# A change to a kernel

A Trainium2 kernel in raw Bass. Each change is traced through the code before it is run; then its result is given, and at the end why.

## The inputs

From the reference program:

~~~python
D_MODEL = 2048
BATCH = 1
SEQ = 256
DEPTH = 1
CTX_LEN = 256
GRID_W = 64
N_MOD = 6
HG_WIDTH = D_MODEL // 2
HG_DK = 128
HG_HEADS = HG_WIDTH // HG_DK
HG_DV = HG_WIDTH // HG_HEADS
HG_CHUNK = 64
HEAD_DIM = 128
ATT_WIDTH = D_MODEL // 2
ATT_HEADS = ATT_WIDTH // HEAD_DIM
ATT_KV_HEADS = ATT_HEADS // 4
ATT_GROUP = ATT_HEADS // ATT_KV_HEADS
KV_WIDTH = ATT_KV_HEADS * HEAD_DIM
WINDOW = 128
ATT_BLOCK = 128
ROPE_THETA = 10000.0
D_FF = 256 * ((8 * D_MODEL // 3 + 255) // 256)
CONV_W = 3
EPS = 1e-6
PROJ_SIZES = (HG_WIDTH, HG_WIDTH, HG_WIDTH, HG_WIDTH, HG_WIDTH, ATT_WIDTH, KV_WIDTH, KV_WIDTH, D_MODEL, D_MODEL)
PROJ_TOTAL = sum(PROJ_SIZES)
F32 = jnp.float32
DEPTH_2 = 2
CHUNK = 64
Q_BLOCK = 128
ROPE_THETA_2 = 500000.0
NORM_EPS = 1e-6
NEG_INF = -1e30
PLE_DIM = 256
A_HEADS = 6
A_Q_RANK = 384
A_KV_RANK = 256
A_NOPE = 128
A_ROPE = 64
A_V = 128
A_WIDTH = A_HEADS * A_V
B_HEADS = 5
B_WIDTH = B_HEADS * HEAD_DIM
IDX_HEADS = 8
IDX_DIM = 64
TOPK_MAX = 256
C_QK = 64
def setup_inputs(seed=0):
    out = dict(first_inputs(seed))
    for name, value in second_inputs(seed + 1).items():
        if name != "x":
            out[name + "_2"] = value
    return out
def setup_inputs(seed=0):
    import zlib
    import numpy as np
    out = dict(_drawn_inputs(seed))
    spreads = {}
    factors = {'b_ada': 3.333,
     'hgrn_lower_bounds': 8.0,
     'q_norm_g': 7.763,
     'k_norm_g': 8.0,
     'attn_sink': 8.0,
     'conv_b': 8.0,
     'norm_g_2': 4.572,
     'q_norm_g_2': 8.0,
     'kv_norm_g_2': 8.0,
     'lam_q1_2': 4.286,
     'lam_k1_2': 8.0,
     'lam_q2_2': 3.212,
     'lam_k2_2': 8.0,
     'subln_g_2': 8.0,
     'final_g_2': 2.789}
    for name, (base, spread) in spreads.items():
        noise = np.random.default_rng([zlib.crc32(name.encode()), seed]).standard_normal(out[name].shape)
        drawn = base * np.exp(spread * noise) if base else spread * noise
        out[name] = __import__('jax').numpy.asarray(drawn.astype(out[name].dtype))
    for name, factor in factors.items():
        out[name] = (out[name] * factor).astype(out[name].dtype)
    return out
~~~

## The kernel

This version passes the check below. Parts that the changes do not touch are left out, as marked.

~~~python
from contextlib import ExitStack
import numpy as np
import concourse.bass as bass
from concourse import mybir
F32 = mybir.dt.float32
F32R = mybir.dt.float32r
I32 = mybir.dt.int32
ALU = mybir.AluOpType
ACT = mybir.ActivationFunctionType
AX = mybir.AxisListType
P = 128
D = 2048
T = 256
NB = T // P
# ... lines 15 to 23 left out
HG, HEADS1, CHUNK = 1024, 8, 64
# ... lines 25 to 82 left out
def program(nc, stream, x, ctx, bounds, k1, k2, cols, rows, rows2, pos, p_t, w_idx, w_uq, w_ukv, w_ple, final_g,
            out):
    with ExitStack() as stack:
        def sem(name):
            return stack.enter_context(nc.semaphore(name))
# ... lines 88 to 124 left out
        bound = sb(over, "bound", [P, 2, 2 * HG])
        logf = sb(over, "logf", [P, NB, 2 * HG])
# ... lines 127 to 154 left out
        z_f = sb(over_f, "z_f", [P, NB, 3 * HG])
# ... lines 156 to 158 left out
        hg_tmp = sb(over, "hg_tmp", [P, HG])
# ... lines 160 to 181 left out
        aff2 = sb(over_y, "aff2", [P, 2, 2, T])
        over_y.close()
        ffn = sb(over, "ffn", [P, NB, D])
        ff_a = sb(over, "ff_a", [P, NB, NW])
        ff_u = sb(over, "ff_u", [P, NB, NW])
        ff_c = sb(over, "ff_c", [P, 4, T])
        ff_h = sb(over, "ff_h", [P, 4, T])
        ff_w = sb(over, "ff_w", [P, 16])
        over.close()
        over = ExitStack()
        angle = sb(over, "angle", [P, 4, NB, 56])
        lam_tmp = sb(over, "lam_tmp", [P, DEPTH_2 * 2, 64])
        over.close()
        mix_s = sb(stack, "mix_s", [P, 2, NK])
        mix_p = sb(stack, "mix_p", [P, 2, NK])
        mix_p2 = sb(stack, "mix_p2", [P, 2, NK])
        mix_pt = sb(stack, "mix_pt", [P, 3, P])
        twice = sb(stack, "twice", [P, NB, 2, 2, 64])
        twice_t = sb(stack, "twice_t", [P, 2, T])
        wi = sb(stack, "wi", [P, KT, HI])
        wi_part = sb(stack, "wi_part", [P, KT, 2 * HI], F32R)
        idx_t = sb(stack, "idx_t", [2 * HI, T])
        idx_w = sb(stack, "idx_w", [P, NB, HI])
        score = sb(stack, "score", [P, NK])
        best = sb(stack, "best", [P, NB, 8])
        pt = sb(stack, "pt", [P, 2, T])
        row2 = sb(stack, "row2", [P, ROWS2_W])
        pos_f = sb(stack, "pos_f", [P, NB])
        pos_i = sb(stack, "pos_i", [P, NB], I32)
        over = ExitStack()
        un = sb(over, "un", [P, NB, D])
        aff3 = sb(over, "aff3", [P, 2, 2, T])
        over.close()
        over = ExitStack()
        ple = sb(over, "ple", [P, 2, D])
        pg_sig = sb(over, "pg_sig", [P, 2, NB, NW])
        pg_tmp = sb(over, "pg_tmp", [P, 2, NB, NW])
        over.close()
        over = ExitStack()
        last_g = sb(over, "last_g", [P, D])
        last = sb(over, "last", [P, NB, D])
        over.close()
        z2 = sb(stack, "z2", [P, NB, Z2])
        def part1(name):
            return const1[:, K1[name][0]:K1[name][1]]
        def part2(name):
            return const2[:, K2[name][0]:K2[name][1]]
        def vec(name):
            return col[:, COLS[name][0]:COLS[name][1]]
        def each(name):
            return row[:, ROWS[name][0]:ROWS[name][1]]
        def wide(ap, n):
            return ap.unsqueeze(2).broadcast_to([P, ap.shape[1], n])
        def over_heads(ap, n):
            return ap.unsqueeze(1).broadcast_to([P, n, ap.shape[1]])
        def heads(ap, n):
            return ap.rearrange("p (h e) -> p h e", h=n)
        mix_pts = (mix_pt, heads(mix_p2[:, 0], 3))
        ident = part2("ident")
        causal = part2("causal")
        scan = [part1("scan")[:, n * P:(n + 1) * P] for n in range(6)]
        after = [part1("after")[:, n * P:(n + 1) * P] for n in range(2)]
        units = [(hf, d, bi, bi if d == 0 else 1 - bi) for hf in range(2) for d in range(2) for bi in range(NB)]
        sums = [(d, b, hf) for d in range(2) for b in range(NB) for hf in range(2)]
        scored = [(hd, b) for hd in range(HEADS1) for b in range(NB)]
        landed = [sem(f"landed{r}") for r in range(RING)]
        hi_ready = sem("hi_ready")
        split = sem("split")
        used = sem("used")
        acc_empty = [sem(f"acc_empty{s}") for s in range(2)]
        work_full = [sem(f"work_full{b}") for b in range(4)]
        work_empty = [sem(f"work_empty{b}") for b in range(4)]
        turn_hi = sem("turn_hi")
        ms_ready = sem("ms_ready")
        root_ready = sem("root_ready")
        sq_ready = sem("sq_ready")
        sq_used = sem("sq_used")
        const_in, x_here, row_in, const1_in = sem("const_in"), sem("x_here"), sem("row_in"), sem("const1_in")
        cols_full = [sem(f"cols_full{s}") for s in range(2)]
        cols_used = [sem(f"cols_used{s}") for s in range(2)]
# ... lines 262 to 268 stand in the diff
        qk_ready, att_neg, att_exp, att_prob, att_hi = (
            sem("qk_ready"), sem("att_neg"), sem("att_exp"), sem("att_prob"), sem("att_hi"))
        att_done, h_in = sem("att_done"), sem("h_in")
        y_ready, h_ready, normed_ready = sem("y_ready"), sem("h_ready"), sem("normed_ready")
        ff_conv, ff_silu, ff_mul, ff_hi, ff_lo = (
            sem("ff_conv"), sem("ff_silu"), sem("ff_mul"), sem("ff_hi"), sem("ff_lo"))
        rows2_in, angle_ready, lam_sum = sem("rows2_in"), sem("angle_ready"), sem("lam_sum")
        rope_ready, lam_exp = sem("rope_ready"), sem("lam_exp")
        uq_in, idx_in, ple_in, last_in, out_done = (
            sem("uq_in"), sem("idx_in"), sem("ple_in"), sem("last_in"), sem("out_done"))
        ffn_done, un_ready, idx_hi, idx_split = sem("ffn_done"), sem("un_ready"), sem("idx_hi"), sem("idx_split")
        c_scaled, c_turned, a_roped = sem("c_scaled"), sem("c_turned"), sem("a_roped")
        b_roped, idx_rel, mix_neg, mix_exp = sem("b_roped"), sem("idx_rel"), sem("mix_neg"), sem("mix_exp")
        pair_ready, gate_silu, mixed = sem("pair_ready"), sem("gate_silu"), sem("mixed")
        c_neg, c_exp = sem("c_neg"), sem("c_exp")
        turned_in, pg_done, last_ready = sem("turned_in"), sem("pg_done"), sem("last_ready")
        block = stack.enter_context(nc.Block())
        @block.sync
        def _(sp):
            def step(i):
                for j in range(UNIT):
                    src = stream[i * UNIT + j]
                    sp.wait_ge(split, i * UNIT + j + 1)
                    sp.dma_start(raw[:, j % RING].rearrange("p k n -> p (k n)"), src).then_inc(landed[j % RING], 16)
            repeat(sp, 0, STEPS, step)
        @block.gpsimd
        def _(pool):
            pool.dma_start(col[:], cols).then_inc(const_in, 16)
            pool.dma_start(const2[:], k2).then_inc(const_in, 16)
            pool.dma_start(x_in[:, 0], x).then_inc(x_here, 16)
            pool.dma_start(x_in[:, 1], ctx).then_inc(x_here, 16)
            pool.dma_start(row[:], rows.partition_broadcast(P)).then_inc(row_in, 16)
# ... lines 301 to 306 stand in the diff
            pool.dma_start(row2[:], rows2.partition_broadcast(P)).then_inc(rows2_in, 16)
            pool.dma_start(pos_i[:], pos).then_inc(rows2_in, 16)
            for l in range(DEPTH_2):
                if l:
                    pool.wait_ge(h_ready, 2 * l + 1)
                pool.dma_start(wi[:], w_idx[l]).then_inc(idx_in, 16)
                pool.dma_start(uq[:], w_uq[l]).then_inc(uq_in, 16)
                pool.dma_start(ukv[:], w_ukv[l]).then_inc(uq_in, 16)
                pool.wait_ge(turned_in, l + 1)
                pool.dma_start(ple[:], w_ple[l]).then_inc(ple_in, 16)
                pool.dma_start(pt[:], p_t[l]).then_inc(ple_in, 16)
            pool.wait_ge(pg_done, DEPTH_2 * 4)
            pool.dma_start(last_g[:], final_g.partition_broadcast(P)).then_inc(last_in, 16)
            pool.wait_ge(last_ready, 1)
            pool.dma_start(out, last[:]).then_inc(out_done, 16)
            pool.wait_ge(out_done, 16)
        @block.tensor
        def _(pe):
            at = Place()
            pe.sem_inc(used, RING)
            def transpose(to, of):
                return pe.transpose(to, of, ident)
            def begin(bank):
                pe.wait_ge(work_empty[bank], at.take(bank))
            def half_unit(hu, slot, hi, lo, kt, bank, start, stop, more=()):
                pe.wait_ge(split, hu + RING + 1)
                for kk in range(2):
                    for hi_, lo_, bank_ in ((hi, lo, bank), *more):
                        for b in range(NB):
                            to = acc[:, bank_ + b, :]
                            own = hi_[:, kt + kk, b * P:(b + 1) * P]
                            rest = lo_[:, kt + kk, b * P:(b + 1) * P]
                            pe.matmul(to, own, w_hi[:, slot, kk], start=start and kk == 0, stop=False)
                            pe.matmul(to, own, w_lo[:, slot, kk], start=False, stop=False)
                            mm = pe.matmul(to, rest, w_hi[:, slot, kk], start=False, stop=stop and kk == 1)
                mm.then_inc(used, 1)
            def product(hu, hi, lo, s, item, n=UNIT, kt=0, slot=0, behind=None):
                pe.wait_ge(acc_empty[s], 2 * item + 2)
                for j in range(n):
                    half_unit(hu + j, (slot + j) % RING, hi, lo, kt + 2 * j, 2 * s, j == 0, j == n - 1)
                    if behind:
                        behind(j)
            def pairs(n, hi, lo, behind=None, source=None, pieces=None):
                hu0, (n0, n1) = at.hu, at.items
                def pair(i, first=False):
                    for s, first_item in ((0, n0), (1, n1)):
                        def piece(j):
                            at_j = i * 2 * UNIT + s * UNIT + j
                            if at_j in pieces:
                                pieces[at_j]()
                        after_ = piece if pieces else None
                        if first and s == 0:
                            first_product(hu0, hi, lo, s, n0, source, after_)
                        else:
                            product(i * (2 * UNIT) + (hu0 + s * UNIT), hi, lo, s, i + first_item, behind=after_)
                        if behind:
                            behind(i, s)
                if source:
                    pair(0, True)
                if pieces:
                    for i in range(1 if source else 0, n):
                        pair(i)
                else:
                    repeat(pe, 1 if source else 0, n, pair)
                at.hu += n * 2 * UNIT
                at.items = [n0 + n, n1 + n]
            def ada_product(hu, s, item, js):
                for j in js:
                    if j == 0:
                        pe.wait_ge(acc_empty[s], item * 2 + 2)
                    pe.wait_ge(split, hu + (j + RING + 1))
                    for kk in range(2):
                        for w in (w_hi, w_lo):
                            mm = pe.matmul(acc[0:4, 2 * s, :], cond[:, 2 * j + kk, :], w[:, j % RING, kk],
                                           start=j + kk == 0 and w is w_hi,
                                           stop=j == UNIT - 1 and kk == 1 and w is w_lo)
                    mm.then_inc(used, 1)
            def ada_pick(s, item, turn_):
                pe.wait_ge(acc_empty[s], item * 2 + 4)
                pe.wait_ge(cols_used[s], turn_ + 1)
# ... lines 387 to 445 left out
            def log_sum(n):
                d, b, hf = sums[n]
                if n == 0:
                    pe.wait_ge(const1_in, 16)
                    pe.wait_ge(log_f, 1)
                begin(n % 4)
                cut = slice(d * HG + hf * NW, d * HG + (hf + 1) * NW)
# ... lines 453 to 456 left out
            def final_state(n):
# ... lines 458 to 460 left out
                for hh in range(4):
                    for b in range(NB):
                        at0 = hf * NW + hh * P
                        mm = pe.matmul(work[:, n, hh * P:(hh + 1) * P], z_f[:, b, d * HG + at0:d * HG + at0 + P],
                                       z_f[:, b, Z_V + at0:Z_V + at0 + P], start=b == 0, stop=b == NB - 1)
                mm.then_inc(work_full[n], 1)
            def decays():
                pe.wait_ge(log_f, 2)
                begin(3)
                for d in range(2):
                    for hd in range(HEADS1):
                        for b in range(NB):
                            o = (d * HEADS1 + hd) * 4 + 2 * b
                            mm = pe.matmul(work[:, 3, o:o + 2], logf[:, b, d * HG + hd * P:d * HG + (hd + 1) * P],
# ... lines 475 to 487 left out
            def scans(u):
                hf, d, bi, b = units[u]
                lf = logf[:, b, d * HG + hf * NW:d * HG + (hf + 1) * NW]
# ... lines 491 to 822 left out
        def _(act):
# ... lines 824 to 885 left out
                for kk in range(2):
                    k = 2 * g + kk
                    of = work[:, m % 4, kk * T:(kk + 1) * T]
                    if shift is None:
                        act.activation(tmp[:, m % 2, kk], of, ACT.Identity, scale=scale[:, k:k + 1])
                    else:
                        act.activation(tmp[:, m % 2, kk], of, ACT.Identity, scale=scale[:, k:k + 1], bias=shift(k))
                act.drain()
                copy(hi[:, 2 * g:2 * g + 2, :], tmp[:, m % 2]).then_inc(turn_hi, 1)
            def along(j, group, half=False):
                if half:
                    gs = range(RING, UNIT) if j == RING - 1 else ()
                else:
                    gs = range(RING) if j == RING - 1 else (j,) if RING <= j < UNIT else ()
                for g in gs:
                    group(g)
            def ahead():
                for j in range(RING):
                    high(at.hu, j)
            def root(n):
                act.wait_ge(ms_ready, at.norm())
                act.activation(rstd[:, 0:n], stat[:, 0:n], ACT.Sqrt).then_inc(root_ready, 1)
            def square_sums(sources, junk_):
                for n, src in enumerate(sources):
                    if n:
                        act.drain()
                    ins = act.activation(junk_(n), src, ACT.Square, accum_out=stat[:, n:n + 1])
                ins.then_inc(sq_ready, 1)
            act.wait_ge(const_in, 32)
            act.activation(cond_f[:], vec("cond").rearrange("p (k c) -> p k c", c=2), ACT.Silu).then_inc(cond_hi, 1)
            act.wait_ge(cond_hi, 1)
            copy(cond[:, :, 0:2], cond_f[:]).then_inc(cond_hi, 1)
            def row_squares(m):
                act.wait_ge(x_here, 32)
                if m:
                    act.drain()
                ins = act.activation(junk[:], x_in[:, m // NB, m % NB], ACT.Square, accum_out=stat[:, m:m + 1])
                if m == 2 * NB - 1:
                    ins.then_inc(sq_ready, 1)
            pieces = {17 + 2 * m: lambda m=m: row_squares(m) for m in range(2 * NB)}
            pieces[28] = lambda: root(2 * NB)
            ada(ADA_FIRST // 2, pieces)
            ahead()
            act.wait_ge(mod_ready, 1)
            def turned_both(m):
                n = m % 2
                turned_scaled(m // 2, m, (a1_hi, a2_hi)[n], aff, scale_col[:, n, :], lambda k: mod[:, k, n:n + 1])
            def along_both(j, group):
                for m in range(8) if j == RING - 1 else (2 * j, 2 * j + 1) if RING <= j < UNIT else ():
                    group(m)
            hu0, at.hu = at.hu, at.hu + SHARED_STEPS * UNIT
            def read_shared(i):
                item_done(i * UNIT + (hu0 + UNIT))
                copy(z[:, 0, bass.ds(i * NW, NW)], acc[:, 0, :]).then_inc(acc_empty[0], 1)
                if isinstance(i, int) and i == SHARED_STEPS - 1:
                    copy(z_kv[:, 0, :], acc[:, 2, :]).then_inc(acc_empty[1], 1)
                else:
                    copy(z_f[:, 0, bass.ds(i * NW, NW)], acc[:, 2, :]).then_inc(acc_empty[1], 1)
            def shared(i, first=False):
                for j in range(UNIT):
                    if not (first and j < RING):
                        high(i * UNIT + hu0, j)
                    if first:
                        along_both(j, turned_both)
                    if j == RING - 2 and not first:
                        read_shared(i - 1)
            shared(0, True)
            repeat(act, 1, SHARED_STEPS, shared)
            read_shared(SHARED_STEPS - 1)
            at.items = [m + SHARED_STEPS for m in at.items]
            def read_alone(i, s):
                copy(z[:, 0, bass.ds(i * (2 * NW) + (SHARED_STEPS + s) * NW, NW)], acc[:, 2 * s, :]
                     ).then_inc(acc_empty[s], 1)
            def all_read():
                for s in range(2):
                    act.wait_ge(acc_empty[s], 2 * at.items[s] + 2)
            def sigmoid_f(zz):
                all_read()
                act.activation(zz[:, :, 0:2 * HG], zz[:, :, 0:2 * HG], ACT.Sigmoid).then_inc(sig_f, 1)
            def bound_exps():
# ... lines 966 to 975 stand in the diff
                act.activation(o_fwd[:, n % 2].rearrange("p h e -> p (h e)"), work[:, n % 4, :], ACT.Exp
                               ).then_inc(work_empty[n % 4], 1)
            def log_x():
                act.activation(logf[:], z[:, :, 0:2 * HG], ACT.Ln).then_inc(log_f, 1)
            def state_out(n):
                full(n)
                copy(state0[:, 4 * n:4 * n + 4, :], heads(work[:, n, :], 4)).then_inc(work_empty[n], 1)
            def decay_exp():
                full(3)
                act.activation(decay[:].rearrange("p h c -> p (h c)"), work[:, 3, 0:64], ACT.Exp
                               ).then_inc(work_empty[3], 1)
            def queries_silu():
# ... lines 988 to 994 stand in the diff
            pairs(ALONE_PAIRS, read_alone, pieces=pieces)
            all_read()
            rest_hu = at.hu
            def rest(p):
                for j in range(RING):
                    high(rest_hu + p * RING, j)
            def rest_rows(n):
                mod_rows(rest_hu + (n + 1) * UNIT, n % 2)
            def flat(ap):
                return ap.rearrange("p h e -> p (h e)")
            def grow():
                full(0)
                act.activation(flat(grown[:, 0]), work[:, 0, :], ACT.Exp)
                act.activation(flat(grown[:, 1]), work[:, 0, :], ACT.Exp, scale=-1.0).then_inc(work_empty[0], 1)
                full(1)
                act.activation(flat(grown[:, 2]), work[:, 1, :], ACT.Exp).then_inc(work_empty[1], 1)
                full(2)
                act.activation(flat(grown[:, 3]), work[:, 2, :], ACT.Exp).then_inc(work_empty[2], 1)
            grow()
            for u, (hf, d, bi, b) in enumerate(units):
                for g in range(2):
                    full(g)
                    copy(flat(grown_t[:, g]), work[:, g, :]).then_inc(work_empty[g], 1)
                at.take(2)
                for _ in range(2 - bi):
                    at.take(3)
                if u:
                    rest_rows(u - 1)
                rest(2 * u)
                if u + 1 < len(units):
                    grow()
                rest(2 * u + 1)
                at.take(0)
                at.take(1)
                if d == 0:
                    act.wait_ge(work_full[1], at.uses[1])
                    copy(flat(o_fwd[:, b]), work[:, 1, :]).then_inc(work_empty[1], 1)
            rest(2 * len(units))
            rest_rows(len(units) - 1)
            act.activation(z[:, :, Z_G:Z_G + HG], z[:, :, Z_G:Z_G + HG], ACT.Silu).then_inc(g_silu, 1)
            for b in range(NB):
                act.wait_ge(sq_used, b + 1)
                act.activation(hg_tmp[:], z[:, b, Z_Q:Z_Q + HG], ACT.Square).then_inc(sq_ready, 1)
            root(NB * HEADS1)
            for g in range(HEADS1 // 2):
                turned(g, a2_hi)
            for n in range(2 * NB):
                act.wait_ge(sq_used, 3 + n)
                b = n % NB
                if n < NB:
                    act.activation(att_tmp[:], z[:, b, Z_AK:Z_AK + 10 * P], ACT.Square).then_inc(sq_ready, 1)
                else:
                    act.activation(att_tmp[:, 0:KV1 * P], z_kv[:, b, KV1 * P:2 * KV1 * P], ACT.Square
                                   ).then_inc(sq_ready, 1)
            root(NB * (10 + KV1))
            for g in range(5):
                full(g % 4)
                to = att_k[:, :, 0:T] if g == 0 else att_q[:, 2 * g - 2:2 * g, :]
                copy(to, work[:, g % 4, :].rearrange("p (k t) -> p k t", k=2)).then_inc(work_empty[g % 4], 1)
            full(1)
            copy(att_k[:, :, T:2 * T], work[:, 1, :].rearrange("p (k t) -> p k t", k=2)).then_inc(work_empty[1], 1)
            def att_softmax(n):
                hd, b = scored[n]
                act.wait_ge(att_neg, n + 1)
                act.activation(att_p[:, n % 2], att_s[:, n % 2], ACT.Exp, bias=neg[:, n % 2, 0:1],
                               accum_out=total[:, n % 2, 0:1])
                act.activation(total[:, n % 2, 1:2], each("sink")[:, hd:hd + 1], ACT.Exp,
                               bias=neg[:, n % 2, 0:1]).then_inc(att_exp, 1)
            act.wait_ge(row_in, 16)
            for n in range(2):
                att_softmax(n)
            for n, (hd, b) in enumerate(scored):
                at.take(2 + n % 2)
                full(0)
                copy(att_pt[:, :, b * P:(b + 1) * P], heads(work[:, 0, :], 4)).then_inc(work_empty[0], 1)
                if n + 2 < len(scored):
                    att_softmax(n + 2)
                if b == NB - 1:
                    full(1)
                    copy(a2_hi[:, KT // 2 + hd, :], work[:, 1, 0:T]).then_inc(att_hi, 1)
# ... lines 1075 to 1274 left out
        def _(dve):
# ... lines 1276 to 1283 left out
            def tt(to, a, op, b):
                return dve.tensor_tensor(to, a, b, op)
# ... lines 1286 to 1291 left out
            def told(sem_):
                dve.drain().then_inc(sem_, 1)
# ... lines 1294 to 1329 left out
            def ada_add(k, s, turn_):
                dve.wait_ge(cols_full[s], turn_ + 1)
                tt(mod[:, bass.ds(k, 4), :], acc[:, 2 * s + 1, 0:8].rearrange("p (k c) -> p k c", c=2), ALU.add,
# ... lines 1333 to 1348 left out
                dve.wait_ge(turn_hi, at.turns)
                at.take(m % 4)
                of = work[:, m % 4, :].rearrange("p (k t) -> p k t", k=2) if tmp is None else tmp[:, m % 2]
                ks = slice(2 * g, 2 * g + 2)
                tt(lo[:, ks, :], of, ALU.subtract, hi[:, ks, :].bitcast(F32)).then_inc(work_empty[m % 4], 1)
            def along(j, group, half=False):
                if half:
                    gs = range(RING, UNIT) if j == RING - 1 else ()
                else:
                    gs = range(RING) if j == RING - 1 else (j,) if RING <= j < UNIT else ()
                for g in gs:
                    group(g)
            def ahead():
                for j in range(RING):
                    low(at.hu, j)
            def inverse_root(n, width):
                ts(stat[:, 0:n], stat[:, 0:n], 1.0 / width, ALU.mult, EPS, ALU.add).then_inc(ms_ready, 1)
                dve.wait_ge(root_ready, at.norm())
                dve.reciprocal(rstd[:, 0:n], rstd[:, 0:n])
                dve.drain()
            def squared():
                squares[0] += 1
                dve.wait_ge(sq_ready, squares[0])
            dve.wait_ge(cond_hi, 2)
            tt(cond[:, :, 2:4], cond_f[:], ALU.subtract, cond[:, :, 0:2].bitcast(F32)).then_inc(cond_ready, 1)
            def row_roots():
                squared()
                inverse_root(2 * NB, D)
            def row_scaled(m):
                cut = x_in[:, m // NB, m % NB]
                ts(cut, cut, rstd[:, m:m + 1], ALU.mult).then_inc(x_normed, 1)
            pieces = {32 + 2 * m: lambda m=m: row_scaled(m) for m in range(2 * NB)}
            pieces[27] = row_roots
            ada(ADA_FIRST // 2, pieces)
            dve.drain()
            for n in range(2):
                stt(scale_col[:, n, :], mod[:, KT:2 * KT, n], 1.0, ALU.add, ALU.mult, vec("norm1"))
            told(mod_ready)
            ahead()
            def turned_both(m):
                turned_low(m // 2, (a1_lo, a2_lo)[m % 2], (a1_hi, a2_hi)[m % 2], aff, m)
            def along_both(j, group):
                for m in range(8) if j == RING - 1 else (2 * j, 2 * j + 1) if RING <= j < UNIT else ():
                    group(m)
            hu0, at.hu = at.hu, at.hu + SHARED_STEPS * UNIT
            def read_shared(i):
                item_done(i * UNIT + (hu0 + UNIT))
                dve.tensor_copy(z[:, 1, bass.ds(i * NW, NW)], acc[:, 1, :]).then_inc(acc_empty[0], 1)
                if isinstance(i, int) and i == SHARED_STEPS - 1:
                    dve.tensor_copy(z_kv[:, 1, :], acc[:, 3, :]).then_inc(acc_empty[1], 1)
                else:
                    dve.tensor_copy(z_f[:, 1, bass.ds(i * NW, NW)], acc[:, 3, :]).then_inc(acc_empty[1], 1)
            def shared(i, first=False):
                for j in range(UNIT):
                    if not (first and j < RING):
                        low(i * UNIT + hu0, j)
                    if first:
                        along_both(j, turned_both)
                    if j == RING - 2 and not first:
                        read_shared(i - 1)
            shared(0, True)
            repeat(dve, 1, SHARED_STEPS, shared)
            read_shared(SHARED_STEPS - 1)
            at.items = [m + SHARED_STEPS for m in at.items]
            def read_alone(i, s):
                dve.tensor_copy(z[:, 1, bass.ds(i * (2 * NW) + (SHARED_STEPS + s) * NW, NW)], acc[:, 2 * s + 1, :]
                                ).then_inc(acc_empty[s], 1)
            def bound_maxima():
                dve.wait_ge(bound_in, 16)
                tt(logf[:, 0], bound[:, 0], ALU.max, bound[:, 1])
                dve.drain()
                tt(bound[:, 0], bound[:, 0], ALU.subtract, logf[:, 0])
            def bound_less():
                tt(bound[:, 1], bound[:, 1], ALU.subtract, logf[:, 0])
                told(bound_max)
            def bound_sums():
                dve.wait_ge(bound_exp, 1)
                tt(logf[:, 0], bound[:, 0], ALU.add, bound[:, 1])
                dve.drain()
                dve.reciprocal(logf[:, 1], logf[:, 0])
            def bounds_out():
                dve.drain()
# ... lines 1431 to 1448 stand in the diff
                ts(zz[:, :, 0:2 * HG], zz[:, :, 0:2 * HG], -1.0, ALU.mult, 1.0, ALU.add)
                dve.drain()
            def key_grown(n):
                d, b, hf = sums[n]
                read(n % 4)
# ... lines 1454 to 1461 stand in the diff
            for s in range(2):
                dve.wait_ge(acc_empty[s], 2 * at.items[s] + 2)
            for n in range(4):
                at.take(n)
            dve.wait_ge(q_silu, 1)
            read(3)
            rest_hu, rest_turn = at.hu, at.ada
            def rest(p):
                for j in range(RING):
                    low(rest_hu + p * RING, j)
            def rest_add(n):
                ada_add((ADA_FIRST + n) * 4, n % 2, rest_turn + n // 2)
            def grow(u):
                hf, d, bi, b = units[u]
                q_cut = heads(z[:, b, Z_Q + hf * NW:Z_Q + (hf + 1) * NW], 4)
                k_cut = heads(z[:, b, d * HG + hf * NW:d * HG + (hf + 1) * NW], 4)
                for g in range(3):
                    dve.wait_ge(work_empty[g], grow_use[g] + 1)
                for g, of in enumerate((q_cut, k_cut, q_cut, k_cut)):
                    ins = tt(grown[:, g], grown[:, g], ALU.mult, of)
                ins.then_inc(grown_ready, 1)
            grow_use = [at.take(g) for g in range(3)]
            grow(0)
            for u, (hf, d, bi, b) in enumerate(units):
                at.take(0)
                at.take(1)
                full(2)
                dve.tensor_copy(grown_t[:, 2], heads(work[:, 2, :], 4)).then_inc(work_empty[2], 1)
                hs = slice(d * HEADS1 + hf * 4, d * HEADS1 + hf * 4 + 4)
                before = state0[:, hs, :] if bi == 0 else state[:, 1]
                for n, c in enumerate(((0, 1) if d == 0 else (1, 0))[:2 - bi]):
                    tt(state[:, n], before, ALU.mult, wide(decay[:, hs, 2 * b + c], P))
                    dve.drain()
                    full(3)
                    tt(state[:, n], state[:, n], ALU.add, heads(work[:, 3, :], 4)).then_inc(work_empty[3], 1)
                    dve.drain()
                    before = state[:, 0]
                rest(2 * u)
                if u + 1 < len(units):
                    grow_use = [at.take(g) for g in range(3)]
                    grow(u + 1)
                if u:
                    rest_add(u - 1)
                full(0)
                dve.copy_predicated(intra[:, d], over_heads(scan[3 * d + 1], 4).bitcast(I32),
                                    heads(work[:, 0, :], 4)).then_inc(work_empty[0], 1)
                rest(2 * u + 1)
                at.take(1)
                if d == 1:
                    q_cut = heads(z[:, b, Z_Q + hf * NW:Z_Q + (hf + 1) * NW], 4)
                    dve.wait_ge(work_full[1], at.uses[1])
                    tt(q_cut, heads(work[:, 1, :], 4), ALU.add, o_fwd[:, b]).then_inc(work_empty[1], 1)
            rest(2 * len(units))
            told(sq_used)
            rest_add(len(units) - 1)
            for b in range(NB):
                squared()
                dve.tensor_reduce(stat[:, b * HEADS1:(b + 1) * HEADS1], heads(hg_tmp[:], HEADS1), AX.X, ALU.add
                                  ).then_inc(sq_used, 1)
            dve.drain()
            inverse_root(NB * HEADS1, P)
            dve.wait_ge(row_in, 16)
            o_cut = [z[:, b, Z_Q:Z_Q + HG] for b in range(NB)]
            for b in range(NB):
                tt(heads(o_cut[b], HEADS1), heads(o_cut[b], HEADS1), ALU.mult,
                   wide(rstd[:, b * HEADS1:(b + 1) * HEADS1], P))
            dve.drain()
            for b in range(NB):
                tt(heads(o_cut[b], HEADS1), heads(o_cut[b], HEADS1), ALU.mult, over_heads(each("hg_norm"), HEADS1))
            dve.drain()
            dve.wait_ge(g_silu, 1)
            for b in range(NB):
                ins = tt(o_cut[b], o_cut[b], ALU.mult, z[:, b, Z_G:Z_G + HG])
            ins.then_inc(rec_ready, 1)
            for g in range(HEADS1 // 2):
                turned_low(g, a2_lo, a2_hi)
            ts(neg_sink[:], each("sink"), -1.0, ALU.mult)
            rows_of = [(n % NB, n < NB, 10 if n < NB else KV1, n * 10 if n < NB else NB * 10 + (n - NB) * KV1)
                       for n in range(2 * NB)]
            for b, is_x, hn, s0 in rows_of:
                squared()
                dve.tensor_reduce(stat[:, s0:s0 + hn], heads(att_tmp[:, 0:hn * P], hn), AX.X, ALU.add)
                told(sq_used)
            inverse_root(NB * (10 + KV1), P)
            for b, is_x, hn, s0 in rows_of:
# ... lines 1547 to 1549 left out
                keys = heads(cut[:, 0:KV1 * P], KV1)
                tt(keys, keys, ALU.mult, over_heads(each("k_norm"), KV1))
                if is_x:
# ... lines 1553 to 1567 left out
                    tt(x2, x2, ALU.add, t1)
                    dve.drain()
            told(qk_ready)
            for bank in (0, 1, 2, 3, 0, 1):
                at.take(bank)
            def att_mask(n):
# ... lines 1574 to 1576 left out
                stt(to[:, 0:T], work[:, bank, 0:T], SCALE1, ALU.mult, ALU.add, part1("window")[:, b * T:(b + 1) * T])
# ... lines 1578 to 1582 left out
            def att_norm(n):
                dve.wait_ge(att_exp, n + 1)
                tt(norm[:, n % 2, 0:1], total[:, n % 2, 0:1], ALU.add, total[:, n % 2, 1:2])
# ... lines 1586 to 1610 left out
            told(att_done)
# ... lines 1612 to 1616 left out
            stt(scale_col[:, 2, :], mod[:, 4 * KT:5 * KT, 0], 1.0, ALU.add, ALU.mult, vec("norm2"))
            told(mod_ready)
# ... lines 1619 to 1621 left out
            def read_att(i):
# ... lines 1623 to 1625 left out
                tt(y[:, :, bass.ds(i * NW, NW)], part[:], ALU.add, sig[:, 1])
# ... lines 1627 to 1638 left out
            told(y_ready)
# ... lines 1640 to 1642 left out
            def read_out(i, s):
# ... lines 1644 to 1648 left out
                tt(h[:, :, cut], h[:, :, cut], ALU.add, part[:])
            pairs(2, read_out, lambda g: turned_low(g, a1_lo, a1_hi))
            told(h_ready)
# ... lines 1652 to 1661 left out
            def read_down(hu_end, n):
# ... lines 1663 to 1665 left out
                tt(cut, cut, ALU.add, acc[:, 2 * s:2 * s + 2, :]).then_inc(acc_empty[s], 2)
            def conv(i):
# ... lines 1668 to 1673 left out
                for q in range(4):
                    ts(ff_c[:, q], a(q, 0, T), ff_w[:, 4 * q + 1:4 * q + 2], ALU.mult, ff_w[:, 4 * q + 3:4 * q + 4],
                       ALU.add)
                dve.drain()
                for q in range(4):
                    stt(ff_c[:, q, 1:T], a(q, 0, T - 1), ff_w[:, 4 * q:4 * q + 1], ALU.mult, ALU.add, ff_c[:, q, 1:T])
                dve.drain()
                for q in range(4):
                    ins = stt(ff_c[:, q, 0:T - 1], a(q, 1, T), ff_w[:, 4 * q + 2:4 * q + 3], ALU.mult, ALU.add,
# ... lines 1683 to 1685 left out
                told(ff_conv)
            def hidden(i):
# ... lines 1688 to 1693 left out
                told(ff_mul)
# ... lines 1695 to 1731 left out
            for n in range(4):
# ... lines 1733 to 1738 left out
                tt(h[:, :, cut], h[:, :, cut], ALU.add, ffn[:, :, cut])
# ... lines 1740 to 1742 left out
            told(ffn_done)
            told(h_ready)
            ahead()
            lam_init = [0.8 - 0.6 * float(np.exp(-0.3 * l)) for l in range(DEPTH_2)]
            def prepare():
# ... lines 1748 to 1754 left out
                ts(turns, ang, 1.0 / (2.0 * np.pi), ALU.mult, MAGIC, ALU.add)
# ... lines 1756 to 1758 left out
                for m, part_ in enumerate(TWO_PI):
                    stt(turn_s, turns, -part_, ALU.mult, ALU.add, ang if m == 0 else turn_s)
                    dve.drain()
                ts(turn_c, turn_s, np.pi / 2, ALU.add)
# ... lines 1763 to 1765 left out
                tt(turn_c, turn_c, ALU.add, turns)
# ... lines 1767 to 1773 left out
                dve.tensor_reduce(lam[:, :, 0:2], lam_tmp[:].rearrange("p (l c) e -> p l c e", c=2), AX.X, ALU.add
# ... lines 1775 to 1781 left out
            def rotate(cut, n, half, b):
# ... lines 1783 to 1793 left out
                tt(x2, x2, ALU.add, t1)
                dve.drain()
            for l in range(DEPTH_2):
# ... lines 1797 to 1820 left out
                def latents_out():
# ... lines 1822 to 1828 left out
                    told(c_turned)
# ... lines 1830 to 1834 left out
                def rope_queries(b):
# ... lines 1836 to 1839 left out
                    if b:
                        told(a_roped)
# ... lines 1842 to 1864 left out
                told(b_roped)
# ... lines 1866 to 1873 left out
                def masked(n, scale, mask):
                    bank, to = 2 + n % 2, mix_s[:, n % 2]
                    full(bank)
                    stt(to, work[:, bank, 0:NK], scale, ALU.mult, ALU.add, mask).then_inc(work_empty[bank], 1)
# ... lines 1878 to 1910 left out
                for hd in range(HI):
                    read(hd % 4)
                    for b, (k0, k1_) in enumerate(KEYS):
# ... lines 1914 to 1916 left out
                        else:
                            ins = stt(score[:, k0:k1_], rel[:, hd % 2, k0:k1_], weight, ALU.mult, ALU.add,
# ... lines 1919 to 1921 left out
                tt(score[:], score[:], ALU.add, causal)
# ... lines 1923 to 1932 left out
                tt(score[:], score[:], ALU.add, causal)
# ... lines 1934 to 1938 left out
                def pair_masked(hd):
                    if hd:
                        dve.wait_ge(c_exp, l * HC + hd)
                    for e in range(2):
                        full(2 + e)
                        stt(mix_s[:, e], work[:, 2 + e, 0:NK], SCALE_C, ALU.mult, ALU.add, causal
# ... lines 1945 to 1952 left out
                for hd in range(HC):
# ... lines 1954 to 1963 left out
                    for b, (k0, k1_) in enumerate(KEYS):
                        ins = stt(probs[:, 0, k0:k1_], probs[:, 1, k0:k1_], weight[:, 1, b:b + 1], ALU.mult, ALU.add,
# ... lines 1966 to 1969 left out
                for b in range(NB):
                    squared()
                    dve.tensor_reduce(stat[:, b * HC:(b + 1) * HC],
                                      heads(mix_s[:].rearrange("p a n -> p (a n)")[:, 0:HC * P], HC), AX.X, ALU.add
# ... lines 1974 to 1986 left out
                told(mixed)
                def read_o(i, s):
                    cut = bass.ds(i * (2 * NW) + s * NW, NW)
                    tt(h[:, :, cut], h[:, :, cut], ALU.add, acc[:, 2 * s:2 * s + 2, :]).then_inc(acc_empty[s], 2)
                def turned_mixed(g):
                    turned_low(g, a2_lo, a2_hi)
                    if g == KT // 2 - 1:
                        told(turned_in)
                pairs(2, read_o, turned_mixed, half=True)
                told(h_ready)
                ahead()
                uses = [m + 2 for m in at.uses]
                def read_gate(i, s):
# ... lines 2000 to 2006 left out
                    tt(h[:, :, cut], h[:, :, cut], ALU.add, pg_tmp[:, s]).then_inc(pg_done, 1)
                pairs(2, read_gate, lambda g: turned_low(g, a1_lo, a1_hi))
                at.uses = [m + 2 for m in uses]
                told(h_ready)
# ... lines 2011 to 2017 left out
            told(last_ready)
# ... lines 2019 to 2056 left out
def kernel(**inputs):
# ... lines 2058 to 2094 left out
    arrays = {
        "stream": np.concatenate(flat), "x": tokens(a["x"][0]), "ctx": tokens(a["ctx"][0]),
        "bounds": a["hgrn_lower_bounds"].reshape(2, 2 * HG), "k1": k1, "k2": k2, "cols": cols, "rows": rows,
# ... lines 2098 to 2113 left out
~~~

## The check

Each version is built for the chip and then run in the instruction-level simulator with its race detector on. The run must end, and the outputs must be finite and agree with the reference within bounds. A version can fail by a data race, a semaphore race, a deadlock, NaN or inf, wrong values, a read of memory that it has not written, or a refusal by the build. The simulator fills memory that was never written with NaN and refuses most reads of bytes that still belong to an earlier tile. The race detector takes semaphore waits and drains, with what follows from them, as order. Queue order serves between TensorE's matmuls and transposes, except in the row-tile case below; on another engine it does not order a compute instruction's write after an earlier compute instruction's read, whatever the distance. It also counts as data races, when nothing orders them, two engines on one PSUM bank and 32-partition quadrant, reads included; two matmuls from different row tiles of one tiling mode into one bank and quadrant; and two Pool instructions in which different Q7 cores both read or both write the same 16 partitions, the cores being counted from each operand's start partition. A wait on an engine's compute instruction covers its earlier compute instructions. Most reads of SBUF or PSUM bytes last written under another tensor's name are refused, padding included.

## Change 1, to the kernel above

~~~diff
--- before.py
+++ after.py
@@ -262,7 +262,8 @@
         cond_hi, cond_ready = sem("cond_hi"), sem("cond_ready")
         mod_ready, x_normed = sem("mod_ready"), sem("x_normed")
         bound_in, bound_max, bound_exp = sem("bound_in"), sem("bound_max"), sem("bound_exp")
-        sig_f, f_ready, log_f = sem("sig_f"), sem("f_ready"), sem("log_f")
+        sig_f, f_ready, f_x_ready, log_f = sem("sig_f"), sem("f_ready"), sem("f_x_ready"), sem("log_f")
+        bounds_ready = sem("bounds_ready")
         k_grown = sem("k_grown")
         q_silu, g_silu = sem("q_silu"), sem("g_silu")
         grown_ready, rec_ready = sem("grown_ready"), sem("rec_ready")
@@ -301,6 +302,14 @@
             pool.dma_start(const1[:], k1).then_inc(const1_in, 16)
             pool.wait_ge(used, RING + UNIT * (ADA_FIRST + SHARED_STEPS))
             pool.dma_start(bound[:], bounds.partition_broadcast(P)).then_inc(bound_in, 16)
+            pool.wait_ge(bounds_ready, 1)
+            pool.wait_ge(sig_f, 2)
+            for b in range(NB):
+                pool.tensor_tensor(z[:, b, 0:2 * HG], z[:, b, 0:2 * HG], bound[:, 1], ALU.mult)
+            pool.drain()
+            for b in range(NB):
+                ins = pool.tensor_tensor(z[:, b, 0:2 * HG], z[:, b, 0:2 * HG], bound[:, 0], ALU.add)
+            ins.then_inc(f_x_ready, 1)
             pool.wait_ge(att_done, 1)
             pool.dma_start(h[:], x).then_inc(h_in, 16)
             pool.wait_ge(ffn_done, 1)
@@ -966,10 +975,10 @@
                 act.wait_ge(bound_max, 1)
                 act.activation(bound[:], bound[:], ACT.Exp).then_inc(bound_exp, 1)
             def log_ctx():
-                act.wait_ge(f_ready, 1)
+                act.wait_ge(f_ready, NB)
                 act.activation(logf[:], z_f[:, :, 0:2 * HG], ACT.Ln).then_inc(log_f, 1)
             def sum_exp(n):
-                act.wait_ge(f_ready, 2)
+                act.wait_ge(f_x_ready, 1)
                 if n >= 2:
                     act.wait_ge(k_grown, n - 1)
                 full(n % 4)
@@ -988,7 +997,7 @@
                 for s in range(2):
                     act.wait_ge(acc_empty[s], 2 * at.items[s] + 6)
                 act.activation(z[:, :, Z_Q:Z_Q + HG], z[:, :, Z_Q:Z_Q + HG], ACT.Silu).then_inc(q_silu, 1)
-            pieces = {0: lambda: sigmoid_f(z_f), 2: lambda: sigmoid_f(z), 9: bound_exps, 21: log_ctx, 39: log_x,
+            pieces = {0: lambda: sigmoid_f(z_f), 2: lambda: sigmoid_f(z), 9: bound_exps, 24: log_ctx, 39: log_x,
                       46: decay_exp, 47: queries_silu}
             pieces.update({30 + n: lambda n=n: sum_exp(n) for n in range(len(sums))})
             pieces.update({42 + n: lambda n=n: state_out(n) for n in range(4)})
@@ -1431,18 +1440,16 @@
                 tt(bound[:, 0], bound[:, 0], ALU.mult, logf[:, 1])
                 dve.drain()
                 ts(bound[:, 1], bound[:, 0], -1.0, ALU.mult, 1.0, ALU.add)
-                dve.drain()
-            def forget_scaled(n, zz):
-                dve.wait_ge(sig_f, n + 1)
-                for b in range(NB):
-                    tt(zz[:, b, 0:2 * HG], zz[:, b, 0:2 * HG], ALU.mult, bound[:, 1])
-            def forget_out(zz):
-                dve.drain()
-                for b in range(NB):
-                    ins = tt(zz[:, b, 0:2 * HG], zz[:, b, 0:2 * HG], ALU.add, bound[:, 0])
-                ins.then_inc(f_ready, 1)
+                told(bounds_ready)
+            def forget_scaled(b):
+                dve.wait_ge(sig_f, 1)
+                tt(z_f[:, b, 0:2 * HG], z_f[:, b, 0:2 * HG], ALU.mult, bound[:, 1])
+            def forget_out(b):
+                dve.drain()
+                tt(z_f[:, b, 0:2 * HG], z_f[:, b, 0:2 * HG], ALU.add, bound[:, 0]).then_inc(f_ready, 1)
             def keys(n, zz):
                 if n == 0:
+                    dve.wait_ge(f_x_ready, 1)
                     dve.drain()
                     dve.memset(intra[:], 0.0)
                 dve.wait_ge(log_f, n + 1)
@@ -1454,8 +1461,8 @@
                 cut = z_f[:, b, d * HG + hf * NW:d * HG + (hf + 1) * NW]
                 tt(cut, cut, ALU.mult, o_fwd[:, n % 2].rearrange("p h e -> p (h e)")).then_inc(k_grown, 1)
             pieces = {5: bound_maxima, 8: bound_less, 11: bound_sums, 14: bounds_out,
-                      17: lambda: forget_scaled(0, z_f), 20: lambda: forget_out(z_f),
-                      23: lambda: forget_scaled(1, z), 26: lambda: forget_out(z), 29: lambda: keys(0, z_f),
+                      17: lambda: forget_scaled(0), 19: lambda: forget_scaled(1), 21: lambda: forget_out(0),
+                      23: lambda: forget_out(1), 29: lambda: keys(0, z_f),
                       44: lambda: keys(1, z)}
             pieces.update({31 + n: lambda n=n: key_grown(n) for n in range(len(sums))})
             pairs(ALONE_PAIRS, read_alone, pieces=pieces)
~~~

### Trace

1. The diff, hunk by hunk.
 - Semaphores: adds `f_x_ready` and `bounds_ready`.
 - Pool: after the `bound` DMA, waits `bounds_ready` 1 and `sig_f` 2. Two in-place multiplies of `z[:, b, 0:2 * HG]` by `bound[:, 1]`, a drain, then two adds of `bound[:, 0]`, the last incrementing `f_x_ready`.
 - ACT: `log_ctx` waits `f_ready` for `NB` instead of 1, `sum_exp` waits `f_x_ready` 1 instead of `f_ready` 2, and `log_ctx` moves from piece 21 to piece 24.
 - DVE: the drain ending `bounds_out` becomes `told(bounds_ready)`. `forget_scaled` and `forget_out` take a block index `b` and touch only `z_f`. `keys(0, ...)` gains a wait on `f_x_ready`.
 - DVE pieces: 17, 19, 21 and 23 hold the four context halves; the `z` pieces at 23 and 26 go.

2. Semaphore counts. `f_ready` was incremented once per tensor, 2 in all. Now `forget_out(0)` and `forget_out(1)` each end in `.then_inc(f_ready, 1)`, so it also reaches 2, both from DVE. Its printed waiter is `act.wait_ge(f_ready, NB)` with NB = 256 / 128 = 2, the full count. `sig_f` reaches 1 at ACT piece 0 and 2 at piece 2; DVE waits 1, Pool waits 2. `bounds_ready` and `f_x_ready` are each incremented once and waited at 1. Every wait has one possible set of increments.

3. Legality of the Pool operands. `z[:, b, 0:2048]` and `bound[:, 1]` are both [128, 2048], and `bound` is allocated with `sb` in SBUF, as DVE uses it. No PSUM is touched; the Trainium skill's PSUM page bars GpSimd only from PSUM. The argument order `(out, in0, in1, op)` matches `dve.tensor_tensor(to, a, b, op)` in `tt`. The allocation of `z` is in left-out lines, but the removed DVE code ran the same in-place operation on these slices, and GpSimd takes elementwise `tensor_tensor`.

4. Does Pool read a finished `bound`? DVE writes `bound[:, 0]` by the multiply, drains, writes `bound[:, 1]` by `ts`, then `told(bounds_ready)` issues `dve.drain().then_inc(sem_, 1)`. The increment sits on a drain behind both writes, so Pool's wait covers them, and through `bound_exp` the ACT Exp and the DMA before it. The replaced drain is still inside `told`, so `forget_scaled(0)` at piece 17 is covered as well.

5. Does Pool read a finished `z`? Columns 0 to 2047 come from `read_shared` trips 0 to 3, half b = 0 from ACT and b = 1 from DVE. `sigmoid_f` runs `all_read()` on both `acc_empty` semaphores first, then rewrites the columns and increments `sig_f`. Waiting for 2 on Pool covers both halves. Meanwhile `read_alone` writes from column `SHARED_STEPS * NW` upward. The printed code sends at least the 3072 columns of `z_f` and then one `z_kv` item, so 7 trips of 512 columns, start 3584. That does not meet 0 to 2047.

6. Pool against itself. The GPSIMD page warns that consecutive Pool instructions do not synchronise the Q7 cores. Every operand here starts at partition 0 and spans 128, so core k reads and writes partitions 16k to 16k+15 in all four. The multiply to add dependence on `z[:, 0]` and `z[:, 1]` crosses `pool.drain()`. The two multiplies write different halves and only read `bound[:, 1]`. The last add carries `f_x_ready`, and a wait on it covers the first add.

7. Who takes `z` after Pool? `log_x` at ACT piece 39 has no wait of its own. `sum_exp(0)` at piece 30 is earlier on ACT and waits `f_x_ready` 1, so the Ln reads finished values. `keys(1, z)` on DVE at piece 44 follows the same wait in `keys(0, z_f)` at piece 29, and waits `log_f` 2, so its overwrite follows the Ln's reads.

8. Could something overwrite `bound` while Pool reads it? `bound` lies in an overlay, and the removed DVE forget pieces were its last readers. The next printed writers that could share bytes are `o_fwd` in `sum_exp` and `intra` in `keys(0)`. The first now waits `f_x_ready`; DVE's own reads of `bound` are behind `f_ready` 2, waited by `log_ctx` at piece 24, earlier on ACT. The second waits `f_x_ready` and then drains DVE before the memset. `state_out` and `grow` come later on ACT than `sum_exp(0)`. This suspicion closes for the printed writers.

9. DVE trips over `z_f`. Piece 17 multiplies b = 0, piece 19 multiplies b = 1, piece 21 drains and adds b = 0, piece 23 drains and adds b = 1. Both multiplies precede the drain of piece 21. `log_ctx` reads both halves only after 2, and overwrites `logf` only after `bounds_out` has read `logf[:, 1]`, which precedes those increments on DVE.

10. Is there a cycle of waits? ACT piece 24 waits for DVE piece 23; what DVE to that point needs from ACT, `sig_f` 1, `bound_exp` and the ordinary splitting, comes at 23 or before. DVE piece 29 waits for Pool, which needs ACT piece 2 and DVE piece 14. ACT piece 30 waits for the same Pool work. Pool's next wait is `att_done`, much later, and its `bound` DMA is issued before the new waits, so nothing upstream is held back.

11. Can PE stall before ACT reaches piece 24? `log_sum(0)` waits `log_f` 1, and its piece number is in left-out lines. ACT converts up to RING half units ahead of PE, and the consumer `sum_exp(0)` is at piece 30. A stall would need `log_sum(0)` several pieces before 24; no printed line shows that.

12. Weighing. Values are the same arithmetic in the same order. The riskiest new access is Pool's late read of `bound` and write of `z` beside ACT and DVE; it closes with `act.wait_ge(f_x_ready, 1)` and `dve.wait_ge(f_x_ready, 1)`. The remaining doubt is the unseen PE piece table and overlay lines. The forecast is a pass.

Verdict before the run: it passes the check (chance of passing: 88 in 100).

### Result

The version passed the check.

## Why change 1 passed

A near version failed with a data race:

~~~text
RaceCondition: Single-core race (core 0)
READ(bound) without proper synchronization with prior op WRITE(bound) which is DVE instruction #190, but this READ is only synchronized with DVE instructions through #189.
Prior Instruction I-14442 : DVE TensorScalarPtr out=[dt.float32@bound_set+2048:[[4096, 128], [1, 2048]]] in=[dt.float32@bound_set:[[4096, 128], [1, 2048]], -1, 1] op0=AluOpType.mult reverse0=False op1=AluOpType.add reverse1=False apply_transpose=False is_tensor_scalar_addr=False is_scalar_tensor_tensor=False is_tensor_tensor_scan=False negate_second_output=False 
[cut]
~~~

From that version to this one:

~~~diff
--- before.py
+++ after.py
@@ -1439,7 +1439,7 @@
                 dve.drain()
                 tt(bound[:, 0], bound[:, 0], ALU.mult, logf[:, 1])
+                dve.drain()
+                ts(bound[:, 1], bound[:, 0], -1.0, ALU.mult, 1.0, ALU.add)
                 told(bounds_ready)
-                ts(bound[:, 1], bound[:, 0], -1.0, ALU.mult, 1.0, ALU.add)
-                dve.drain()
             def forget_scaled(b):
                 dve.wait_ge(sig_f, 1)
~~~

The easiest place to break is the hand-over of `bound` from DVE to Pool. `bounds_out` writes `bound[:, 0]` with a multiply, drains, and writes `bound[:, 1]` with `ts`. Only then comes `told(bounds_ready)`, which is `dve.drain().then_inc(sem_, 1)`. Pool's `pool.wait_ge(bounds_ready, 1)` therefore covers both rows before the multiplies read `bound[:, 1]` and the adds read `bound[:, 0]`.

The near version placed `told(bounds_ready)` before `ts(bound[:, 1], ...)`. Its drain covered the multiply, but the write of `bound[:, 1]` came after the increment. The message fits: the prior write is DVE instruction #190, a TensorScalarPtr with mult and add into `bound_set+2048`, the second row, while the read is ordered only through #189. The message is cut before it names the reader; it is likely Pool's first multiply.

The deciding rule comes from the check and the message: a wait on an engine's increment that sits on a compute instruction or a drain covers that engine's compute instructions up to the increment, and none after it. At the other end, `act.wait_ge(f_x_ready, 1)` and `dve.wait_ge(f_x_ready, 1)` hold the later users of `z` behind Pool's last add.

The trace in hindsight. The forecast was right. Step 4 decided it, placing the increment on a drain behind both writes of `bound`; the near version's message confirms that this order matters. Step 5 took 512 columns per item from left-out lines, but `hf * NW` with two halves of `HG` = 1024 supports it: 6 items fill the 3072 columns of `z_f`, the `z_kv` item makes 7, and 7 × 512 = 3584. Step 8 rested on unseen overlay lines in supposing that `o_fwd` or `intra` may share bytes with `bound`; step 11 rested on the unseen PE piece table. The pass settles both for the simulator: no race on reused bytes and no stall were reported. It settles nothing for the chip.

To carry over. When work moves to another engine behind a new semaphore, check that the increment stands after the last write of every buffer row the new reader uses, not merely after a drain in the same function.
